# A change to a kernel

A Trainium2 kernel in raw Bass. Each change is traced through the code before it is run; then its result is given, and at the end why.

## The inputs

From the reference program:

~~~python
D_MODEL = 1024
BATCH = 1
SEQ = 512
DEPTH = 1
CHUNK = 64
EPS = 1e-6
FFN_DIM = 2816
GLA_HEADS = 4
GLA_DK = D_MODEL // 2
GLA_DV = D_MODEL
GLA_HK = GLA_DK // GLA_HEADS
GLA_HV = GLA_DV // GLA_HEADS
GLA_GK_RANK = 16
GLA_GATE_NORM = 16.0
SSM_D_INNER = 2 * D_MODEL
SSM_HEADDIM = 64
SSM_HEADS = SSM_D_INNER // SSM_HEADDIM
SSM_GROUPS = 8
SSM_HPG = SSM_HEADS // SSM_GROUPS
SSM_DSTATE = 128
SSM_CONV = 4
SSM_CONV_DIM = SSM_D_INNER + 2 * SSM_GROUPS * SSM_DSTATE
ATT_HEADS = 16
ATT_HD = D_MODEL // ATT_HEADS
ATT_W = ATT_HEADS * ATT_HD
ATT_LEFT_CHUNKS = 8
ATT_MAX_REL = 256
N_BRANCH = 3
IN_SIZES = (GLA_DK, GLA_DK, GLA_DV, GLA_DV, GLA_GK_RANK, SSM_D_INNER, SSM_CONV_DIM, SSM_HEADS, ATT_W, ATT_W, ATT_W, N_BRANCH * D_MODEL)
N_IN = sum(IN_SIZES)
kernel_name = 'hybrid_gla_ssd_chunkattn_macaron'
F32 = jnp.float32
~~~

The reference program's inputs, by name, type and shape:

~~~text
x: float32 [1, 512, 1024]
ffn1_norm: float32 [1, 1024]
ffn1_w_gate: float32 [1, 1024, 2816]
ffn1_w_up: float32 [1, 1024, 2816]
ffn1_w_down: float32 [1, 2816, 1024]
mix_norm: float32 [1, 1024]
w_in: float32 [1, 1024, 15408]
gla_w_gk: float32 [1, 16, 512]
gla_b_gk: float32 [1, 512]
gla_norm: float32 [1, 256]
ssm_conv_w: float32 [1, 4, 4096]
ssm_conv_b: float32 [1, 4096]
ssm_dt_bias: float32 [1, 32]
ssm_A_log: float32 [1, 32]
ssm_D: float32 [1, 32]
ssm_norm: float32 [1, 2048]
attn_rel_bias: float32 [1, 513, 16]
gate_bias: float32 [1, 3072]
w_branch_gla: float32 [1, 1024, 1024]
w_branch_ssm: float32 [1, 2048, 1024]
w_branch_attn: float32 [1, 1024, 1024]
w_out: float32 [1, 1024, 1024]
ffn2_norm: float32 [1, 1024]
ffn2_w_gate: float32 [1, 1024, 2816]
ffn2_w_up: float32 [1, 1024, 2816]
ffn2_w_down: float32 [1, 2816, 1024]
final_norm: float32 [1024]
~~~

## The kernel

This version passes the check below. Parts that the changes do not touch are left out, as marked.

~~~python
from contextlib import ExitStack
import numpy as np
import concourse.bass as bass
from concourse import mybir
F32 = mybir.dt.float32
F32R = mybir.dt.float32r
ALU = mybir.AluOpType
ACT = mybir.ActivationFunctionType
P = 128
T = 512
D = 1024
KT = D // P
FFN = 2816
FT = FFN // P
TT = T // P
CH = 64
NCH = T // CH
HG = 4
NG = 8
HPG = 4
HS = NG * HPG
NQ = 4
# ... lines 23 to 27 left out
SLAB = 1024
# ... lines 29 to 32 left out
N_SSM = N_SMALL + 1
N_MERGE1 = N_SSM + 6 * NG
N_GLA = N_MERGE1 + 3 * KT
N_ATT = N_GLA + 6 * HG
N_MERGE2 = N_ATT + 6 * NQ
N_OUT = N_MERGE2 + 4 * KT
N_FFN2 = N_OUT + KT
N_DOWN2 = N_FFN2 + 2 * FT
# ... lines 41 to 48 stand in the diff
NCST = C_DTB + HS
# ... lines 50 to 92 left out
def after(name, r, j=0):
    return PER[name] * (r + 1) + j + 1
def last(name, r):
    return PER[name] * (r + 1) + PER[name] if not isinstance(r, int) or r >= 0 else PER[name]
def build(nc, a, out):
    ctx = ExitStack()
    with ctx:
        def sb(name, shape, dt=F32, stack=None):
            return (stack or ctx).enter_context(nc.sbuf_tensor(name, shape, dt))
        h = sb("h", [P, KT, T])
        UH = sb("UH", [P, KT, T], F32R)
        UL = sb("UL", [P, KT, T], F32R)
# ... lines 105 to 108 left out
        half_gate_bias = sb("half_gate_bias", [P, 3 * KT])
# ... lines 110 to 115 left out
        LR = sb("LR", [16, T])
# ... lines 117 to 119 left out
        gconv = sb("gconv", [P, 20])
# ... lines 121 to 127 stand in the diff
        dump = sb("dump", [P, 256])
        r = ExitStack()
# ... lines 130 to 137 left out
        SH = sb("SH", [P, 2 * NG, T], F32R, r)
        SL = sb("SL", [P, 2 * NG, T], F32R, r)
        w = ExitStack()
        XT = sb("XT", [P, 2, T], F32, w)
        BT = sb("BT", [P, T], F32, w)
        CT = sb("CT", [P, T], F32, w)
# ... lines 144 to 158 left out
        Y = sb("Y", [P, TT, 256], F32, w)
        ss4 = sb("ss4", [P, TT], F32, w)
        w.close()
        r.close()
        r = ExitStack()
# ... lines 164 to 183 stand in the diff
        GTH = sb("GTH", [P, 2, T], F32, w)
        GA = sb("GA", [P, TT, CH], F32, w)
        GS = sb("GS", [P, NCH, 256], F32, w)
        GO = sb("GO", [P, TT, 256], F32, w)
# ... lines 188 to 198 stand in the diff
        mx = sb("mx", [P, TT], F32, w)
# ... lines 200 to 202 left out
        w.close()
# ... lines 204 to 210 stand in the diff
        I01 = ctx.enter_context(nc.psum_tensor("I01", [P, 2 * T], F32))
        I2 = ctx.enter_context(nc.psum_tensor("I2", [P, T], F32))
        I34 = ctx.enter_context(nc.psum_tensor("I34", [P, 2 * T], F32))
        sems = {}
        def sem(name):
            sems[name] = ctx.enter_context(nc.semaphore(name))
            return sems[name]
        slab_landed = [sem(f"slab_landed{s}") for s in range(RING)]
        split_hi, split_lo, slab_done = sem("split_hi"), sem("split_lo"), sem("slab_done")
        g_free = [sem(f"g_free{s}") for s in range(3)]
        gate_scaled, gate_ready, gate_rms, hid_ready, hh_ready, hl_ready = (
            sem("gate_scaled"), sem("gate_ready"), sem("gate_rms"), sem("hid_ready"), sem("hh_ready"), sem("hl_ready"))
        h_updated, squared, acc_updated = sem("h_updated"), sem("squared"), sem("acc_updated")
        acc_clear = sem("acc_clear")
        norm_sums, norm_var, norm_rstd, norm_diag, norm_bc = (
            sem("norm_sums"), sem("norm_var"), sem("norm_rstd"), sem("norm_diag"), sem("norm_bc"))
        ut_ready, uh_ready, ul_ready = sem("ut_ready"), sem("uh_ready"), sem("ul_ready")
        rms_ready, raw_read, raw_taps = sem("rms_ready"), sem("raw_read"), sem("raw_taps")
# ... lines 229 to 236 stand in the diff
        bias_landed = [sem(f"bias_landed{s}") for s in range(2)]
        bias_masked = sem("bias_masked")
        taps = sem("taps")
        for group in ROUND.values():
            for name in group:
# ... lines 242 to 248 stand in the diff
        def bc(ap, n):
# ... lines 250 to 274 left out
        def _(pool):
# ... lines 276 to 307 left out
            def gla(hd):
                pool.wait_ge(sems["gla_var"], after("gla_var", hd))
                inc(nc.gpsimd.tensor_tensor(rstd4[:], var4[:], minus_half[:], ALU.pow), "gla_rstd")
# ... lines 311 to 321 left out
            for m in range(KT):
                pool.wait_ge(uh_ready, 16 + m + 1)
                nc.gpsimd.tensor_tensor(UL[:, m, :], ut[:, m % 2, :], UH[:, m, :].bitcast(F32),
# ... lines 325 to 339 stand in the diff
        @block.tensor
        def _(pe):
            for name, k in ROUND["tensor"].items():
                pe.sem_inc(sems[name], k)
            mm = nc.tensor.matmul
            def need_slab(n):
                pe.wait_ge(split_lo, n.value + 1)
            def blocks(dst, n, k0, k1, RH, RL, begin, end):
                last_ins = None
                for which, (W, R) in enumerate(((WH, RH), (WH, RL), (WL, RH))):
                    for k in range(k0, k1):
                        last_ins = mm(dst, W[:, n.slot, (k - k0) * P:(k - k0 + 1) * P], R[:, k, :],
                                      start=begin and which == 0 and k == k0,
                                      stop=end and which == 2 and k == k1 - 1)
                return last_ins
            def fm(dst, n, RH, RL):
                need_slab(n)
                blocks(dst, n, 0, KT, RH, RL, True, True).then_inc(slab_done, 1)
# ... lines 358 to 400 left out
            def bank_free(wn):
                pe.wait_ge(g_free[wn.slot], wn.free)
# ... lines 403 to 460 left out
                pe.wait_ge(sems["ssm_lo"], last("ssm_lo", g - 1))
# ... lines 462 to 492 left out
            def ssm_intra():
                for c in range(NCH):
                    j, s = c // 2, half(c)
                    for rr in range(HPG):
                        ins = mm(I01[s, j * 256 + rr * CH:j * 256 + (rr + 1) * CH], M[s, j, rr, :],
                                 XDT[s, j, rr * CH:(rr + 1) * CH], start=True, stop=True)
                inc(ins, "intra_done")
            def ssm_inter(g):
                pe.wait_ge(sems["m_ready"], after("m_ready", g))
                pe.wait_ge(sems["ssm_chain"], last("ssm_chain", g))
                for c in range(NCH):
                    ins = mm(I34[half(c), (c // 2) * 256:(c // 2 + 1) * 256], CT[:, c * CH:(c + 1) * CH],
                             SS[:, c, :], start=True, stop=True)
                inc(ins, "inter_done")
            def turn_back(src, dst, ready, g, done):
                pe.wait_ge(sems[ready], last(ready, g))
                for f in range(2):
                    for j in range(TT):
                        ins = nc.tensor.transpose(dst[:, f * T + j * P:f * T + (j + 1) * P],
# ... lines 512 to 542 stand in the diff
            n, wn = At(N_SSM), At(W_SSM)
            bank_free(wn)
# ... lines 545 to 558 left out
            pe.wait_ge(dt_act, 6)
# ... lines 560 to 578 stand in the diff
                    ins = mm(I2[half(c), (c // 2) * CH:(c // 2 + 1) * CH], KH[:, c * CH:(c + 1) * CH],
                             QH[:, c * CH:(c + 1) * CH], start=True, stop=True)
                inc(ins, "gla_a_done")
                pe.wait_ge(sems["gla_lo"], last("gla_lo", hd - 1))
# ... lines 583 to 588 stand in the diff
                pe.wait_ge(sems["gla_o_ready"], last("gla_o_ready", hd - 1))
# ... lines 590 to 597 left out
            def gla_o(hd):
                pe.wait_ge(sems["gla_a_masked"], after("gla_a_masked", hd))
                pe.wait_ge(sems["gla_chain"], last("gla_chain", hd))
                pe.wait_ge(sems["gla_qt"], after("gla_qt", hd))
                for c in range(NCH):
                    j, s = c // 2, half(c)
                    dst = I01[s, j * 256:(j + 1) * 256]
# ... lines 605 to 627 stand in the diff
                    for t in range(4):
                        bank_read(At(W_ATT + 6 * q + t))
                    if q == 0:
                        pe.wait_ge(sems["gla_lo"], last("gla_lo", HG - 1))
# ... lines 632 to 638 stand in the diff
                pe.wait_ge(sems["att_p"], after("att_p", q, e))
# ... lines 640 to 664 left out
            def att_part(q, k):
# ... lines 666 to 671 left out
                else:
                    if k == 12:
# ... lines 674 to 705 stand in the diff
                fm(I01[:, (m % 2) * T:(m % 2 + 1) * T], At(N_OUT + m), MH, ML)
# ... lines 707 to 710 left out
        def _(act):
            for name, k in ROUND["scalar"].items():
# ... lines 713 to 719 stand in the diff
                if isinstance(n.value, int) and n.value >= N_SLABS:
                    return
                act.wait_ge(slab_landed[n.slot], 16 * n.turn + 16)
                if n.k >= RING:
                    act.wait_ge(slab_done, n.value - RING + 1)
                nc.scalar.copy(WH[:, n.slot, :], RAW[:, n.slot, :]).then_inc(split_hi, 1)
            def raw_hi(m, stage):
# ... lines 727 to 729 left out
                else:
# ... lines 731 to 740 stand in the diff
                    act.wait_ge(out_ready, m + 1)
                    act.dma_start(out[:, m, :], h[:, m, :]).then_inc(stored, 16)
                act.wait_ge(stored, 16 * KT)
            def ffn(f):
# ... lines 745 to 761 left out
                def down(m, n, t):
# ... lines 763 to 770 stand in the diff
                for m in (KT - 2, KT - 1):
                    down(m, At(nd + 3 * m), m % 2)
            def dt_exp():
                act.wait_ge(dt_dve, DT_ABS)
                A(dtw[:, 2, :], dtw[:, 1, :], ACT.Exp, scale=-1.0).then_inc(dt_act, 1)
                A(minus_a[:], cst[:, C_ALOG:C_ALOG + HS], ACT.Exp).then_inc(dt_act, 1)
# ... lines 777 to 824 left out
            def evict_hi(src, dstH, k0, scale, turned, g, name):
                act.wait_ge(sems[turned], last(turned, g))
                for f in range(2):
                    inc(A(dstH[:, bass.ds(k0 + f, 1), :].rearrange("p a t -> p (a t)"), src[:, f * T:(f + 1) * T],
# ... lines 829 to 840 stand in the diff
            hi(At(1))
# ... lines 842 to 855 left out
            def ssm_proj(p, n, wn, inner):
# ... lines 857 to 868 left out
                if inner is not None:
                    evict_hi(I01, SH, 2 * inner, ssm_norm_cols, "ssm_turned", inner, "ssm_hi")
            ssm_proj(0, At(N_SSM), At(W_SSM), None)
# ... lines 872 to 890 stand in the diff
                A(EX[:, 1, :], TB[:, 0, :], ACT.Exp, scale=-1 / GATE_NORM)
                A(EX[:, 2, :], BB[:, p, :], ACT.Exp, scale=1 / GATE_NORM)
# ... lines 893 to 902 left out
                    act.wait_ge(sems["gla_kt_turned"], after("gla_kt_turned", inner))
# ... lines 904 to 923 left out
            def gla_squares(hd):
                act.wait_ge(sems["gla_o_done"], after("gla_o_done", hd))
# ... lines 926 to 936 stand in the diff
# ... lines 937 to 939 left out
                act.dma_start(bias[0:CH, s, 0:T - CH], a["rel"][hd, 0:CH, 0:T - CH]).then_inc(bias_landed[s], 16)
                act.dma_start(bias[CH:P, s, :], a["rel"][hd, CH:P, :]).then_inc(bias_landed[s], 16)
            def att_out(q, t, n, wn):
# ... lines 943 to 949 stand in the diff
                    ins = nc.scalar.copy(dst, G[:, (wn + t).slot, :])
                ins.then_inc(g_free[(wn + t).slot], 1)
                hi(n + t + 3)
            def att_v(q, n, wn):
                act.wait_ge(slab_done, n.value + 6)
# ... lines 955 to 967 left out
            def att_pt(q, e):
# ... lines 969 to 980 stand in the diff
                    att_exp(q, e)
                    if 4 * q + e + 2 < 16:
# ... lines 983 to 1003 stand in the diff
                square(m, 2, m % 2)
# ... lines 1005 to 1007 left out
        def _(dve):
            for name, k in ROUND["vector"].items():
                dve.sem_inc(sems[name], k)
            dve.sem_inc(hid_ready, HID0)
# ... lines 1012 to 1018 stand in the diff
            def lo(n):
                if isinstance(n.value, int) and n.value >= N_SLABS:
                    return
                dve.wait_ge(split_hi, n.value + 1)
                V.tensor_tensor(WL[:, n.slot, :], RAW[:, n.slot, :], WH[:, n.slot, :].bitcast(F32),
                                ALU.subtract).then_inc(split_lo, 1)
# ... lines 1025 to 1154 left out
                dve.wait_ge(sems["ssm_lo"], last("ssm_lo", g - 1))
# ... lines 1156 to 1235 left out
                dve.wait_ge(sems["ssm_turned"], last("ssm_turned", g - 1))
# ... lines 1237 to 1251 left out
                    inc(V.tensor_scalar(Y[:, j, :], Y[:, j, :], rstd4[:, j:j + 1], None, ALU.mult), "ssm_scaled")
            def evict_lo(src, dH, dL, k0, scale, hi_name, g, name):
                for f in range(2):
# ... lines 1255 to 1274 stand in the diff
                            ALU.mult).then_inc(half_bias, 1)
            lo(At(0))
# ... lines 1277 to 1318 left out
            gla_norm_cols = [cst[:, C_GN + f:C_GN + f + 1] for f in range(2)]
            ssm_proj(0, At(N_SSM), At(W_SSM), None)
            with dve.Fori(0, NG - 1) as i:
                taps_n[0] = 0
# ... lines 1323 to 1353 stand in the diff
                                       ALU.subtract).then_inc(gk_dve, 1)
                k += 1
                dve.wait_ge(gk_dve, k)
# ... lines 1357 to 1362 stand in the diff
                dve.wait_ge(sems["gla_exp"], last("gla_exp", p - 1))
                b3 = chunks(BB[:, p, :])
# ... lines 1365 to 1380 left out
                dve.wait_ge(sems["gla_kt_turned"], last("gla_kt_turned", p - 1))
# ... lines 1382 to 1384 left out
                dve.wait_ge(sems["gla_o_ready"], last("gla_o_ready", p - 1))
# ... lines 1386 to 1405 left out
            def gla_out(hd):
                dve.wait_ge(sems["gla_squares"], last("gla_squares", hd))
                inc(V.tensor_scalar(var4[:], gss4[:], 4.0 / 256, 4 * EPS, ALU.mult, ALU.add), "gla_var")
                dve.wait_ge(sems["gla_rstd"], last("gla_rstd", hd))
                dve.wait_ge(sems["gla_turned"], last("gla_turned", hd - 1))
                for j in range(TT):
                    inc(V.scalar_tensor_tensor(GO[:, j, :], I01[:, j * 256:(j + 1) * 256], rstd4[:, j:j + 1],
# ... lines 1413 to 1422 stand in the diff
                dve.wait_ge(sems["att_s"], after("att_s", q, e))
# ... lines 1424 to 1435 left out
            def att_rest(q, e):
# ... lines 1437 to 1446 left out
                dve.wait_ge(sems["att_pv"], after("att_pv", q, e))
# ... lines 1448 to 1479 stand in the diff
                residual(m, 2, At(N_OUT + m), m % 2, 1.0)
# ... lines 1481 to 1485 left out
            for m in range(KT):
                V.scalar_tensor_tensor(h[:, m, :], h[:, m, :], cst[:, C_NF + m:C_NF + m + 1], I34[:, 0:T],
# ... lines 1488 to 1494 stand in the diff
def fm_slabs(w):
    k = w.shape[0] // P
    return np.ascontiguousarray(w.reshape(k, P, -1, P).transpose(2, 1, 0, 3)).reshape(-1, P, k * P)
# ... lines 1498 to 1503 left out
    for c, (k0, k1) in enumerate(DOWN_K):
        out[:, c, :, 0:(k1 - k0) * P] = t[:, :, k0 * P:k1 * P]
    return out.reshape(-1, P, SLAB)
def interleave(*parts):
    return np.concatenate(parts, axis=1).reshape(-1, P, SLAB)
def lay_out(i):
# ... lines 1510 to 1516 left out
    gate = fm_slabs(gates).reshape(3, KT, 1, P, SLAB)
    def rounds(s, n):
        return s.reshape(n, -1, P, SLAB)
# ... lines 1520 to 1535 stand in the diff
    ]
# ... lines 1537 to 1574 left out
~~~

## The check

Each version is built for the chip and then run in the instruction-level simulator with its race detector on. The run must end, and the outputs must be finite and agree with the reference within bounds. A version can fail by a data race, a semaphore race, a deadlock, NaN or inf, wrong values, a read of memory that it has not written, or a refusal by the build. The simulator fills memory that was never written with NaN and refuses most reads of bytes that still belong to an earlier tile.

## Change 1, to the kernel above

~~~diff
--- before.py
+++ after.py
@@ -41,8 +41,11 @@
 N_SLABS = N_DOWN2 + 3 * KT
 DOWN_K = ((0, 8), (8, 15), (15, 22))
 W_SSM = 1
-W_GLA = W_SSM + 6 * NG
+W_MERGE1 = W_SSM + 6 * NG
+W_GLA = W_MERGE1 + 2 * KT
 W_ATT = W_GLA + 6 * HG
+W_MERGE2 = W_ATT + 6 * NQ
+MERGE2_HEAD = ((0, 0), (0, 1), (0, 2), (1, 0), (1, 1), (0, 3), (1, 2), (1, 3))
 C_N1, C_NM, C_N2, C_NF, C_GN, C_GB, C_GATE, C_CONV, C_GRP = 0, 8, 16, 24, 32, 34, 38, 64, 224
 C_ALOG = C_GRP + 6 * NG
 C_DTB = C_ALOG + HS
@@ -121,7 +124,7 @@
         ggrp = sb("ggrp", [P, 6])
         gsc = sb("gsc", [P, 24, HPG])
         minus_a = sb("minus_a", [P, HS])
-        ut = sb("ut", [P, 2, T])
+        ut = sb("ut", [P, 3, T])
         gate_th = ut
         WGK = sb("WGK", [16, 512])
         rms = sb("rms", [P, T])
@@ -164,20 +167,6 @@
         GH = sb("GH", [P, KT, T], F32R, r)
         GL = sb("GL", [P, KT, T], F32R, r)
         w = ExitStack()
-        BB = sb("BB", [P, HG, T], F32, w)
-        EX = sb("EX", [P, 4, T], F32, w)
-        TB = sb("TB", [P, 2, T], F32, w)
-        QR = sb("QR", [P, T], F32, w)
-        QH = sb("QH", [P, T], F32, w)
-        QT = sb("QT", [P, T], F32, w)
-        KH = sb("KH", [P, T], F32, w)
-        KT_ = sb("KT_", [P, T], F32, w)
-        RM = sb("RM", [P, T], F32, w)
-        w.close()
-        AH = sb("AH", [P, KT, T], F32R, r)
-        AL = sb("AL", [P, KT, T], F32R, r)
-        merged = sb("merged", [P, KT, T], F32, r)
-        w = ExitStack()
         KK = sb("KK", [P, TT, P], F32, w)
         GV = sb("GV", [P, TT, 256], F32, w)
         GR = sb("GR", [P, TT, 256], F32, w)
@@ -188,11 +177,28 @@
         EL = sb("EL", [P, NCH], F32, w)
         gss4 = sb("gss4", [P, TT], F32, w)
         w.close()
+        AH = sb("AH", [P, KT, T], F32R, r)
+        AL = sb("AL", [P, KT, T], F32R, r)
+        merged = sb("merged", [P, KT, T], F32, r)
         w = ExitStack()
-        AQ = sb("AQ", [P, 2, 2, T], F32, w)
-        AK = sb("AK", [P, 2, 2, T], F32, w)
+        BB = sb("BB", [P, HG, T], F32, w)
+        EX = sb("EX", [P, 4, T], F32, w)
+        TB = sb("TB", [P, 2, T], F32, w)
+        RM = sb("RM", [P, T], F32, w)
+        QR = sb("QR", [P, T], F32, w)
+        QT = sb("QT", [P, T], F32, w)
+        QH = sb("QH", [P, T], F32, w)
+        KH = sb("KH", [P, T], F32, w)
+        KT_ = sb("KT_", [P, T], F32, w)
+        w.close()
+        w = ExitStack()
+        AQ, AK = [None, None], [None, None]
+        AQ[0] = sb("AQ0", [P, 2, T], F32, w)
+        AK[0] = sb("AK0", [P, 2, T], F32, w)
         AV = sb("AV", [P, TT, 256], F32, w)
         bias = sb("bias", [P, 2, T], F32, w)
+        AQ[1] = sb("AQ1", [P, 2, T], F32, w)
+        AK[1] = sb("AK1", [P, 2, T], F32, w)
         PR = sb("PR", [P, 1280], F32, w)
         PT = sb("PT", [P, 1280], F32, w)
         AO = sb("AO", [P, TT, 256], F32, w)
@@ -204,7 +210,6 @@
         w = ExitStack()
         MH = sb("MH", [P, KT, T], F32R, w)
         ML = sb("ML", [P, KT, T], F32R, w)
-        MT = sb("MT", [P, 2, T], F32, w)
         w.close()
         r.close()
         G = ctx.enter_context(nc.psum_tensor("G", [P, 3, T], F32))
@@ -229,8 +234,7 @@
         x_landed = [sem(f"x_landed{s}") for s in range(KT // 2)]
         cst_landed, wgk_landed = sem("cst_landed"), sem("wgk_landed")
         consts, half_bias, lr_ready = sem("consts"), sem("half_bias"), sem("lr_ready")
-        m_gate, m_y, m_sum, m_final, mh_ready, ml_ready = (
-            sem("m_gate"), sem("m_y"), sem("m_sum"), sem("m_final"), sem("mh_ready"), sem("ml_ready"))
+        m_sum, m_final, mh_ready, ml_ready = sem("m_sum"), sem("m_final"), sem("mh_ready"), sem("ml_ready")
         out_ready, stored = sem("out_ready"), sem("stored")
         dt_act, dt_dve, dt_pe = sem("dt_act"), sem("dt_dve"), sem("dt_pe")
         gk_act, gk_dve, gk_pe, gk_pool = sem("gk_act"), sem("gk_dve"), sem("gk_pe"), sem("gk_pool")
@@ -242,7 +246,7 @@
                 sem(name)
         def inc(ins, name):
             return ins.then_inc(sems[name], 1)
-        HID0, GATE0, RES0, PAIR0 = 2, 1, 2, 1
+        HID0, GATE0, RES0 = 2, 1, 2
         def update(c):
             bank, k = c % 2, c // 2 % 2
             return (I01, I34)[c // 4][:, bank * T + k * 256:bank * T + (k + 1) * 256]
@@ -325,15 +329,17 @@
                                         ALU.subtract).then_inc(ul_ready, 1)
             with pool.Fori(0, NG) as i:
                 ssm(i)
-            pool.wait_ge(m_y, PAIR0 + KT)
+            pool.wait_ge(sems["ssm_lo"], last("ssm_lo", NG - 1))
             nc.gpsimd.memset(RM[:], 1.0).then_inc(gk_pool, 1)
             pool.wait_ge(gk_pool, 1)
             nc.gpsimd.memset(RM[:].rearrange("p (c t) -> p c t", t=CH)[:, :, 0:1], 0.0).then_inc(gk_pool, 1)
-            for hd in range(HG):
+            for hd in range(HG - 1):
                 gla(hd)
-            pool.wait_ge(sems["gla_turned"], last("gla_turned", HG - 1))
+            k_last = At(W_GLA + 6 * (HG - 1) + 3)
+            pool.wait_ge(g_free[k_last.slot], k_last.read)
             for s in range(2):
                 nc.gpsimd.memset(bias[0:CH, s, T - CH:T], MASKED).then_inc(bias_masked, 1)
+            gla(HG - 1)
             norm(2)
             ffn(1)
             norm(3)
@@ -512,31 +518,29 @@
                                                   src[:, j, f * P:(f + 1) * P], ident[:])
                 inc(ins, done)
             def project(n, wn, kinds, between):
-                t = 0
+                t = u = 0
                 for kind in kinds:
                     if kind == "fm":
                         bank_free(wn + t)
                         fm(G[:, (wn + t).slot, :], n + t, UH, UL)
-                        t += 1
+                        between.get(u, lambda: None)()
+                        t, u = t + 1, u + 1
                     else:
                         bank_free(wn + t)
                         bank_free(wn + t + 1)
                         for j in range(TT):
                             tm_tile(n + t, wn + t, j)
-                        t += 2
-                    if t in between:
-                        between[t]()
-            def merge(b_slabs, n, q, RH, RL, k_slabs):
-                pe.wait_ge(m_gate, PAIR0 + q)
-                fm(I01[:, 0:T], n, UH, UL)
-                pe.wait_ge(m_y, PAIR0 + q)
-                for s in range(k_slabs):
-                    need_slab(n + 1 + s)
-                    m_dst = I01[:, T:2 * T]
-                    nn = n + 1 + s
-                    blocks_off(m_dst, nn, s * KT, RH, RL, s == 0, s == k_slabs - 1).then_inc(slab_done, 1)
-            def blocks_off(dst, n, k0, RH, RL, begin, end):
-                return blocks(dst, n, k0, k0 + KT, RH, RL, begin, end)
+                            between.get(u + j, lambda: None)()
+                        t, u = t + 2, u + 4
+            def output(n, wn, RH, RL):
+                bank_free(wn)
+                fm(G[:, wn.slot, :], n, RH, RL)
+            def output_half(n, wn, half_no):
+                if half_no == 0:
+                    bank_free(wn)
+                need_slab(n)
+                blocks(G[:, wn.slot, :], n, half_no * KT, half_no * KT + KT, SH, SL, half_no == 0,
+                       half_no == 1).then_inc(slab_done, 1)
             ffn(0)
             fm_fresh(G[:, 0, :], At(N_SMALL), 1)
             norm_total(1)
@@ -560,19 +564,35 @@
             SSM_KINDS = ("fm", "fm", "fm", "fm", "tm")
             with pe.Fori(0, NG - 1) as i:
                 project(At(N_SSM + 6, i, 6), At(W_SSM + 6, i, 6), SSM_KINDS, {
-                    1: lambda: ssm_turn(i), 2: lambda: ssm_cb_u(i), 4: lambda: (ssm_inter(i), ssm_intra()),
-                    6: lambda: turn_back(Y, I01, "ssm_scaled", i, "ssm_turned")})
+                    0: lambda: ssm_turn(i), 1: lambda: ssm_cb_u(i), 3: lambda: (ssm_inter(i), ssm_intra()),
+                    7: lambda: turn_back(Y, I01, "ssm_scaled", i, "ssm_turned")})
             g = NG - 1
+            n, wn = At(N_MERGE1), At(W_MERGE1)
             ssm_turn(g)
+            output(n, wn, UH, UL)
             ssm_cb_u(g)
+            output_half(n + 1, wn + 1, 0)
             ssm_inter(g)
             ssm_intra()
+            output(n + 2, wn + 2, UH, UL)
             turn_back(Y, I01, "ssm_scaled", g, "ssm_turned")
+            output_half(n + 3, wn + 3, 0)
             pe.wait_ge(sems["ssm_lo"], last("ssm_lo", NG - 1))
-            with pe.Fori(0, KT // 2) as i:
-                for t in range(2):
-                    merge(1, At(N_MERGE1 + 3 * t, i, 6), 2 * i + t, SH, SL, 2)
-            def gla_a_u(hd):
+            pe.wait_ge(lr_ready, 1)
+            pe.wait_ge(wgk_landed, 16)
+            for hd in range(HG):
+                dst = (I01[:, 0:T], I01[:, T:], I34[:, 0:T], I34[:, T:])[hd]
+                ins = mm(dst, WGK[:, hd * P:(hd + 1) * P], LR[:], start=True, stop=True)
+            ins.then_inc(gk_pe, 1)
+            output_half(n + 4, wn + 1, 1)
+            output_half(n + 5, wn + 3, 1)
+            with pe.Fori(0, 2) as i:
+                for t in range(3):
+                    n, wn = At(N_MERGE1 + 6 + 3 * t, i, 9), At(W_MERGE1 + 4 + 2 * t, i, 6)
+                    output(n, wn, UH, UL)
+                    output_half(n + 1, wn + 1, 0)
+                    output_half(n + 2, wn + 1, 1)
+            def gla_a(hd):
                 pe.wait_ge(sems["gla_qh"], after("gla_qh", hd))
                 bank_read(At(W_GLA + 6 * hd + 3))
                 for c in range(NCH):
@@ -583,6 +603,7 @@
                 for j in range(TT):
                     ins = nc.tensor.transpose(I34[:, j * P:(j + 1) * P], KT_[:, j * P:(j + 1) * P], ident[:])
                 inc(ins, "gla_kt_turned")
+            def gla_u(hd):
                 pe.wait_ge(sems["gla_kt_copied"], after("gla_kt_copied", hd))
                 for s in range(2):
                     bank_read(At(W_GLA + 6 * hd + 1 + s))
@@ -605,23 +626,13 @@
                     mm(dst, GA[s, j, :], GV[s, j, :], start=True, stop=False)
                     ins = mm(dst, QT[:, c * CH:(c + 1) * CH], GS[:, c, :], start=False, stop=True)
                 inc(ins, "gla_o_done")
-            pe.wait_ge(m_y, PAIR0 + KT)
-            pe.wait_ge(wgk_landed, 16)
-            for hd in range(HG):
-                dst = (I01[:, 0:T], I01[:, T:], I34[:, 0:T], I34[:, T:])[hd]
-                ins = mm(dst, WGK[:, hd * P:(hd + 1) * P], LR[:], start=True, stop=True)
-            ins.then_inc(gk_pe, 1)
             GLA_KINDS = ("fm", "tm", "fm", "tm")
             project(At(N_GLA), At(W_GLA), GLA_KINDS, {})
             pe.wait_ge(gk_dve, GK_EVICTED)
             for hd in range(HG - 1):
                 project(At(N_GLA + 6 * (hd + 1)), At(W_GLA + 6 * (hd + 1)), GLA_KINDS, {
-                    1: lambda: gla_a_u(hd), 3: lambda: gla_o(hd),
-                    6: lambda: turn_back(GO, I34, "gla_o_ready", hd, "gla_turned")})
-            hd = HG - 1
-            gla_a_u(hd)
-            gla_o(hd)
-            turn_back(GO, I34, "gla_o_ready", hd, "gla_turned")
+                    0: lambda: gla_a(hd), 1: lambda: gla_u(hd), 5: lambda: gla_o(hd),
+                    8: lambda: turn_back(GO, I34, "gla_o_ready", hd, "gla_turned")})
             def att_s(q, e):
                 f, s, par = e // 2, slice(CH * (e % 2), CH * (e % 2) + CH), q % 2
                 if e == 0:
@@ -632,7 +643,7 @@
                 pe.wait_ge(sems["att_o"], after("att_o", q, e - 1))
                 for i in (3, 2, 0, 1):
                     dst = {3: I01[:, 0:512], 2: I01[:, 512:896], 0: I01[:, 896:1024], 1: I2[:, 0:256]}[i]
-                    ins = mm(dst, AQ[s, par, f, i * P:(i + 1) * P], AK[s, par, f, 0:(i + 1) * P],
+                    ins = mm(dst, AQ[par][s, f, i * P:(i + 1) * P], AK[par][s, f, 0:(i + 1) * P],
                              start=True, stop=True)
                 inc(ins, "att_s")
             def att_turn(q, e):
@@ -674,32 +685,44 @@
                         bank_free(wn + 4)
                         bank_free(wn + 5)
                     tm_tile(n + 4, wn + 4, k - 12)
+            hd = HG - 1
+            gla_a(hd)
             for k in range(16):
                 att_part(0, k)
+                if k == 1:
+                    gla_u(hd)
+                if k == 6:
+                    gla_o(hd)
+                if k == 12:
+                    turn_back(GO, I34, "gla_o_ready", hd, "gla_turned")
+            def merge2_part(nt, kind, n, wn):
+                output(n, wn, *((UH, UL), (GH, GL), (UH, UL), (AH, AL))[kind])
+            def merge2_head(k):
+                merge2_part(*MERGE2_HEAD[k], At(N_MERGE2 + k), At(W_MERGE2 + k))
             for q in range(NQ):
+                more = q + 1 < NQ
                 for e in range(4):
                     att_s(q, e)
-                    if q + 1 < NQ:
+                    if more:
                         att_part(q + 1, 4 * e)
                         att_part(q + 1, 4 * e + 1)
+                    else:
+                        merge2_head(e)
                     att_turn(q, e)
-                    if q + 1 < NQ:
+                    if more:
                         att_part(q + 1, 4 * e + 2)
                     att_pv(q, e)
-                    if q + 1 < NQ:
+                    if more:
                         att_part(q + 1, 4 * e + 3)
+                if not more:
+                    merge2_head(4)
                 turn_back(AO, I34, "att_o", q, "att_o_turned")
             pe.wait_ge(sems["att_lo"], last("att_lo", NQ - 1))
-            def merge2(nt, n):
-                merge(0, n, KT + 2 * nt, GH, GL, 1)
-                merge(2, n + 2, KT + 2 * nt + 1, AH, AL, 1)
+            for k in range(5, 8):
+                merge2_head(k)
             with pe.Fori(0, 2) as i:
-                for t in range(3):
-                    merge2(3 * i + t, At(N_MERGE2 + 4 * t, i, 12))
-            for nt in (6, 7):
-                merge2(nt, At(N_MERGE2 + 4 * nt))
-            pe.wait_ge(m_y, PAIR0 + 3 * KT)
-            pe.wait_ge(m_gate, PAIR0 + 3 * KT)
+                for k in range(12):
+                    merge2_part(None, k % 4, At(N_MERGE2 + 8 + k, i, 12), At(W_MERGE2 + 8 + k, i, 12))
             pe.wait_ge(ml_ready, KT)
             for m in range(KT):
                 pe.wait_ge(h_updated, 8 + m + 1)
@@ -713,7 +736,6 @@
                 act.sem_inc(sems[name], k)
             for bank in range(3):
                 act.sem_inc(g_free[bank], 1)
-            act.sem_inc(m_gate, PAIR0)
             act.wait_ge(cst_landed, 16)
             A = nc.scalar.activation
             def hi(n):
@@ -731,10 +753,11 @@
                     act.wait_ge(h_updated, RES0 + 8 * (k - 1) + m + 1)
                 A(UH[:, bass.ds(m, 1), :].rearrange("p a t -> p (a t)"), h[:, bass.ds(m, 1), :].rearrange("p a t -> p (a t)"),
                   ACT.Copy, scale=cst[:, bass.ds((C_N1, C_NM, C_N2)[k] + m, 1)]).then_inc(uh_ready, 1)
-            def square(m, k, slot):
-                if k:
-                    act.wait_ge(h_updated, RES0 + 8 * (k - 1) + m + 1)
-                act.wait_ge(acc_updated, 8 * k + m + 1)
+            def square(m, k, slot, wait=True):
+                if wait:
+                    act.wait_ge(acc_updated, 8 * k + m + 1)
+                    if k:
+                        act.wait_ge(h_updated, RES0 + 8 * (k - 1) + m + 1)
                 A(sq[:, slot, :], h[:, bass.ds(m, 1), :].rearrange("p a t -> p (a t)"), ACT.Square).then_inc(squared, 1)
             def store():
                 for m in range(KT):
@@ -763,8 +786,9 @@
                     for c in range(3):
                         hi(n + 3 + c)
                     if f == 0:
+                        act.wait_ge(acc_updated, 8 + m + 1)
                         raw_hi(m, 1)
-                    square(m, 1 if f == 0 else 3, t)
+                    square(m, 1 if f == 0 else 3, t, f == 1)
                 with act.Fori(0, KT // 2 - 1) as i:
                     for t in range(2):
                         down(2 * i + t, At(nd + 3 * t, i, 6), t)
@@ -829,12 +853,10 @@
                           ACT.Copy, scale=scale[f]), name)
             ssm_norm_cols = [ggrp[:, f:f + 1] for f in range(2)]
             gla_norm_cols = [cst[:, C_GN + f:C_GN + f + 1] for f in range(2)]
-            def merge_gate(q, slot, n, gate_col, n_ahead):
+            def gate_tanh(wn, slot, n, col):
                 act.wait_ge(slab_done, n.value + 1)
-                A(gate_th[:, slot, :], I01[:, 0:T], ACT.Tanh, bias=half_gate_bias[:, bass.ds(gate_col, 1)],
-                  scale=0.5).then_inc(m_gate, 1)
-                for s in range(n_ahead):
-                    hi(n + 3 + s)
+                A(gate_th[:, slot, :], G[:, wn.slot, :], ACT.Tanh, bias=half_gate_bias[:, bass.ds(col, 1)],
+                  scale=0.5).then_inc(g_free[wn.slot], 1)
             hi(At(0))
             for m in range(KT):
                 raw_hi(m, 0)
@@ -872,19 +894,32 @@
             with act.Fori(0, NG - 1) as i:
                 ssm_proj(i + 1, At(N_SSM + 6, i, 6), At(W_SSM + 6, i, 6), i)
             g = NG - 1
+            n, wn = At(N_MERGE1), At(W_MERGE1)
             ssm_copy_exp(g)
+            gate_tanh(wn, 0, n, KT)
+            hi(n + 3)
+            hi(n + 4)
+            gate_tanh(wn + 2, 1, n + 2, KT + 1)
+            hi(n + 5)
             ssm_squares(g)
             evict_hi(I01, SH, 2 * g, ssm_norm_cols, "ssm_turned", g, "ssm_hi")
-            with act.Fori(0, KT // 2) as i:
-                for t in range(2):
-                    merge_gate(2 * i + t, t, At(N_MERGE1 + 3 * t, i, 6), KT + 2 * i + t, 3)
+            for s in (6, 7, 8):
+                hi(n + s)
             act.preload_act_table_set("natural_log_exp_and_others")
             for hd in range(HG):
-                act.wait_ge(gk_dve, 1 + 2 * (hd + 1))
+                act.wait_ge(gk_dve, 2 * (hd + 1))
                 A(EX[:, hd, :], EX[:, hd, :], ACT.Exp, scale=-1.0).then_inc(gk_act, 1)
                 act.wait_ge(gk_act, 2 * hd + 1)
                 A(EX[:, hd, :], EX[:, hd, :], ACT.Ln, bias=1.0).then_inc(gk_act, 1)
             act.preload_act_table_set("exp_and_others")
+            with act.Fori(0, 2) as i:
+                for t in range(3):
+                    n, wn = At(N_MERGE1 + 6 + 3 * t, i, 9), At(W_MERGE1 + 4 + 2 * t, i, 6)
+                    used = wn + (-3)
+                    act.wait_ge(g_free[used.slot], used.read)
+                    gate_tanh(wn, (2 + t) % 3, n, KT + 3 * i + t + 2)
+                    for s in (3, 4, 5):
+                        hi(n + s)
             def gla_exps(p):
                 act.wait_ge(sems["gla_t"], last("gla_t", p))
                 A(EX[:, 0, :], TB[:, 0, :], ACT.Exp, scale=1 / GATE_NORM)
@@ -926,11 +961,6 @@
                 squares(lambda j: I01[:, j * 256:(j + 1) * 256], gss4, "gla_squares", hd)
             for p in range(HG):
                 gla_proj(p, At(N_GLA + 6 * p), At(W_GLA + 6 * p), p - 1 if p else None)
-            hd = HG - 1
-            act.wait_ge(sems["gla_kt_turned"], after("gla_kt_turned", hd))
-            inc(nc.scalar.copy(KK[:].rearrange("p j c -> p (j c)"), I34[:, 0:T]), "gla_kt_copied")
-            gla_squares(hd)
-            evict_hi(I34, GH, 2 * hd, gla_norm_cols, "gla_turned", hd, "gla_hi")
             def load_bias(hd):
                 s = hd % 2
                 if hd >= 2:
@@ -943,7 +973,7 @@
                 act.wait_ge(slab_done, n.value + t + 1)
                 par, kind, f = q % 2, t % 2, t // 2
                 act.wait_ge(sems["att_pv"], last("att_pv", q - 2) if q >= 2 else PER["att_pv"])
-                dst = (AQ, AK)[kind][:, par, f, :]
+                dst = (AQ, AK)[kind][par][:, f, :]
                 if kind == 0:
                     ins = nc.scalar.mul(dst, G[:, (wn + t).slot, :], ATT_SCALE)
                 else:
@@ -969,12 +999,32 @@
                 act.wait_ge(sems["att_turned"], after("att_turned", q, e))
                 act.wait_ge(sems["att_pv"], after("att_pv", q, e - 1))
                 inc(nc.scalar.copy(PT[:, 0:T], I34[:, 0:T]), "att_pt_a")
+            hd = HG - 1
+            n, wn = At(N_ATT), At(W_ATT)
+            act.wait_ge(sems["gla_kt_turned"], after("gla_kt_turned", hd))
+            inc(nc.scalar.copy(KK[:].rearrange("p j c -> p (j c)"), I34[:, 0:T]), "gla_kt_copied")
             load_bias(0)
             load_bias(1)
-            n, wn = At(N_ATT), At(W_ATT)
-            for t in range(4):
-                att_out(0, t, n, wn)
+            att_out(0, 0, n, wn)
+            att_out(0, 1, n, wn)
+            gla_squares(hd)
+            att_out(0, 2, n, wn)
+            att_out(0, 3, n, wn)
+            evict_hi(I34, GH, 2 * hd, gla_norm_cols, "gla_turned", hd, "gla_hi")
             att_v(0, n, wn)
+            def merge2_part(nt, kind, n, wn):
+                if kind in (0, 2):
+                    if not isinstance(nt, int) or nt:
+                        act.wait_ge(m_final if kind else m_sum, nt)
+                    gate_tanh(wn, kind // 2, n, kind * KT + nt)
+                hi(n + 3)
+                if kind == 3:
+                    act.wait_ge(m_final, nt + 1)
+                    A(MH[:, bass.ds(nt, 1), :].rearrange("p a t -> p (a t)"),
+                      merged[:, bass.ds(nt, 1), :].rearrange("p a t -> p (a t)"), ACT.Copy,
+                      scale=0.5).then_inc(mh_ready, 1)
+            def merge2_head(k):
+                merge2_part(*MERGE2_HEAD[k], At(N_MERGE2 + k), At(W_MERGE2 + k))
             for q in range(NQ):
                 n, wn = At(N_ATT + 6 * (q + 1)), At(W_ATT + 6 * (q + 1))
                 for e in range(4):
@@ -983,21 +1033,19 @@
                         load_bias(4 * q + e + 2)
                     if q + 1 < NQ:
                         att_out(q + 1, e, n, wn)
+                    else:
+                        merge2_head(e)
                     att_pt(q, e)
                 if q + 1 < NQ:
                     att_v(q + 1, n, wn)
+                else:
+                    merge2_head(4)
                 evict_hi(I34, AH, 2 * q, (1.0, 1.0), "att_o_turned", q, "att_hi")
-            def merge2(nt, n):
-                for b, o in ((0, 0), (2, 2)):
-                    merge_gate(None, o // 2, n + o, b * KT + nt, 2)
-                act.wait_ge(m_final, nt + 1)
-                A(MH[:, bass.ds(nt, 1), :].rearrange("p a t -> p (a t)"),
-                  merged[:, bass.ds(nt, 1), :].rearrange("p a t -> p (a t)"), ACT.Copy, scale=0.5).then_inc(mh_ready, 1)
+            for k in range(5, 8):
+                merge2_head(k)
             with act.Fori(0, 2) as i:
-                for t in range(3):
-                    merge2(3 * i + t, At(N_MERGE2 + 4 * t, i, 12))
-            for nt in (6, 7):
-                merge2(nt, At(N_MERGE2 + 4 * nt))
+                for k in range(12):
+                    merge2_part(3 * i + k // 4 + 2, k % 4, At(N_MERGE2 + 8 + k, i, 12), At(W_MERGE2 + 8 + k, i, 12))
             for m in range(KT):
                 hi(At(N_OUT + m + 3))
                 raw_hi(m, 3)
@@ -1012,7 +1060,6 @@
             dve.sem_inc(gate_scaled, GATE0)
             dve.sem_inc(h_updated, RES0)
             dve.sem_inc(acc_updated, RES0)
-            dve.sem_inc(m_y, PAIR0)
             V = nc.vector
             def tile_of(ap, k):
                 return ap[:, bass.ds(k, 1), :].rearrange("p a t -> p (a t)")
@@ -1255,20 +1302,29 @@
                     dve.wait_ge(sems[hi_name], after(hi_name, g, f))
                     inc(V.scalar_tensor_tensor(tile_of(dL, k0 + f), src[:, f * T:(f + 1) * T], scale[f],
                                                tile_of(dH, k0 + f).bitcast(F32), ALU.mult, ALU.subtract), name)
-            def merge_y(q, slot, n, nt, first_branch, last_branch, b):
-                dve.wait_ge(m_gate, PAIR0 + q + 1)
+            def take_output(wn, gate_wn, n, slot, nt):
+                dve.wait_ge(g_free[gate_wn.slot], gate_wn.read)
                 dve.wait_ge(slab_done, n.value + 1)
-                if b == 1:
-                    V.scalar_tensor_tensor(tile_of(merged, nt), gate_th[:, slot, :], 1.0, I01[:, T:2 * T],
-                                           ALU.add, ALU.mult).then_inc(m_y, 1)
-                    return
-                V.scalar_tensor_tensor(MT[:, slot, :], gate_th[:, slot, :], 1.0, I01[:, T:2 * T],
-                                       ALU.add, ALU.mult).then_inc(m_y, 1)
-                dve.wait_ge(m_y, PAIR0 + q + 1)
-                if last_branch:
-                    dve.wait_ge(m_sum, nt + 1)
-                V.tensor_tensor(tile_of(merged, nt), tile_of(merged, nt), MT[:, slot, :],
-                                ALU.add).then_inc(m_final if last_branch else m_sum, 1)
+                dst = gate_th[:, slot, :] if nt is None else tile_of(merged, nt)
+                V.scalar_tensor_tensor(dst, gate_th[:, slot, :], 1.0, G[:, wn.slot, :],
+                                       ALU.add, ALU.mult).then_inc(g_free[wn.slot], 1)
+            def merge2_part(nt, kind, n, wn, gate_wn):
+                if kind in (1, 3):
+                    take_output(wn, gate_wn, n, kind // 2, None)
+                    dve.wait_ge(g_free[wn.slot], wn.read)
+                    if kind == 3:
+                        dve.wait_ge(m_sum, nt + 1)
+                    V.tensor_tensor(tile_of(merged, nt), tile_of(merged, nt), gate_th[:, kind // 2, :],
+                                    ALU.add).then_inc(m_final if kind == 3 else m_sum, 1)
+                lo(n + 3)
+                if kind == 3:
+                    dve.wait_ge(mh_ready, nt + 1)
+                    V.scalar_tensor_tensor(tile_of(ML, nt), tile_of(merged, nt), 0.5, tile_of(MH, nt).bitcast(F32),
+                                           ALU.mult, ALU.subtract).then_inc(ml_ready, 1)
+            def merge2_head(k):
+                nt, kind = MERGE2_HEAD[k]
+                gate = MERGE2_HEAD.index((nt, kind - kind % 2))
+                merge2_part(nt, kind, At(N_MERGE2 + k), At(W_MERGE2 + k), At(W_MERGE2 + gate))
             clear_acc(0)
             dve.wait_ge(cst_landed, 16)
             V.tensor_scalar(half_gate_bias[:], cst[:, C_GATE:C_GATE + 3 * KT], 0.5, None,
@@ -1323,31 +1379,39 @@
                 taps_base[0] = lambda k: 8 * i + 8 + k
                 ssm_proj(i + 1, At(N_SSM + 6, i, 6), At(W_SSM + 6, i, 6), i)
             g = NG - 1
+            n, wn = At(N_MERGE1), At(W_MERGE1)
             group_consts(g)
             ssm_x(g)
+            lo(n + 3)
             ssm_m(g)
             ssm_chain(g)
+            lo(n + 4)
+            lo(n + 5)
             ssm_y(g)
             ssm_scale(g)
             evict_lo(I01, SH, SL, 2 * g, ssm_norm_cols, "ssm_hi", g, "ssm_lo")
-            with dve.Fori(0, KT // 2) as i:
-                for t in range(2):
-                    n = At(N_MERGE1 + 3 * t, i, 6)
-                    lo(n + 3)
-                    lo(n + 4)
-                    merge_y(2 * i + t, t, n + 2, 2 * i + t, True, True, 1)
-                    lo(n + 5)
+            lo(n + 6)
+            take_output(wn + 1, wn, n + 4, 0, 0)
+            lo(n + 7)
+            take_output(wn + 3, wn + 2, n + 5, 1, 1)
+            lo(n + 8)
             dve.wait_ge(gk_pe, 1)
-            dve.wait_ge(gk_pool, 2)
-            V.memset(GS[:, 0, :], 0.0).then_inc(gk_dve, 1)
             for hd in range(HG):
                 src = (I01[:, 0:T], I01[:, T:], I34[:, 0:T], I34[:, T:])[hd]
                 V.tensor_scalar(BB[:, hd, :], src, cst[:, C_GB + hd:C_GB + hd + 1], None, ALU.add).then_inc(gk_dve, 1)
-                dve.wait_ge(gk_dve, 1 + 2 * hd + 1)
+                dve.wait_ge(gk_dve, 2 * hd + 1)
                 V.scalar_tensor_tensor(EX[:, hd, :], BB[:, hd, :], -1.0, BB[:, hd, :], ALU.mult,
                                        ALU.max).then_inc(gk_dve, 1)
-            k = 1 + 2 * HG
+            with dve.Fori(0, 2) as i:
+                for t in range(3):
+                    n, wn = At(N_MERGE1 + 6 + 3 * t, i, 9), At(W_MERGE1 + 4 + 2 * t, i, 6)
+                    lo(n + 3)
+                    lo(n + 4)
+                    take_output(wn + 1, wn, n + 2, (2 + t) % 3, 3 * i + t + 2)
+                    lo(n + 5)
+            k = 2 * HG
             assert k == GK_EVICTED
+            dve.wait_ge(gk_pool, 2)
             for hd in range(HG):
                 dve.wait_ge(gk_act, 2 * hd + 2)
                 V.scalar_tensor_tensor(TB[:, hd % 2, :], BB[:, hd, :], 0.0, EX[:, hd, :], ALU.min,
@@ -1357,6 +1421,7 @@
                 V.tensor_tensor_scan(BB[:, hd, :], RM[:], TB[:, hd % 2, :], 0.0, ALU.mult, ALU.add).then_inc(gk_dve, 1)
                 k += 1
                 dve.wait_ge(gk_dve, k)
+            V.memset(GS[:, 0, :], 0.0).then_inc(gk_dve, 1)
             def chunks(ap):
                 return ap.rearrange("p (c t) -> p c t", t=CH)
             def gla_proj(p, n, wn, inner):
@@ -1413,10 +1478,6 @@
                                                GR[:, j, :], ALU.mult, ALU.mult), "gla_o_ready")
             for p in range(HG):
                 gla_proj(p, At(N_GLA + 6 * p), At(W_GLA + 6 * p), p - 1 if p else None)
-            hd = HG - 1
-            gla_a_chain(hd)
-            gla_out(hd)
-            evict_lo(I34, GH, GL, 2 * hd, gla_norm_cols, "gla_hi", hd, "gla_lo")
             def att_score(q, e):
                 hd = 4 * q + e
                 s = hd % 2
@@ -1448,32 +1509,37 @@
                 inc(V.tensor_tensor(AO[:, :, e * CH:(e + 1) * CH],
                                     I01[:, 0:256].rearrange("p (j c) -> p j c", c=CH), bc(rc[:], CH), ALU.mult),
                     "att_o")
-            for s in range(6):
-                lo(At(N_ATT + 3 + s))
+            hd = HG - 1
+            gla_a_chain(hd)
+            lo(At(N_ATT + 3))
+            lo(At(N_ATT + 4))
+            gla_out(hd)
+            lo(At(N_ATT + 5))
+            lo(At(N_ATT + 6))
+            evict_lo(I34, GH, GL, 2 * hd, gla_norm_cols, "gla_hi", hd, "gla_lo")
+            lo(At(N_ATT + 7))
+            lo(At(N_ATT + 8))
             for q in range(NQ):
                 n = At(N_ATT + 6 * (q + 1))
                 for e in range(4):
                     att_score(q, e)
                     if q + 1 < NQ:
                         lo(n + e + 3)
+                    else:
+                        merge2_head(e)
                     att_rest(q, e)
                 if q + 1 < NQ:
                     lo(n + 7)
                     lo(n + 8)
+                else:
+                    merge2_head(4)
                 evict_lo(I34, AH, AL, 2 * q, (1.0, 1.0), "att_hi", q, "att_lo")
-            def merge2(nt, n):
-                for b, o in ((0, 0), (2, 2)):
-                    lo(n + o + 3)
-                    merge_y(KT + 2 * nt + o // 2, o // 2, n + o + 1, nt, None, b == 2, b)
-                    lo(n + o + 4)
-                dve.wait_ge(mh_ready, nt + 1)
-                V.scalar_tensor_tensor(tile_of(ML, nt), tile_of(merged, nt), 0.5, tile_of(MH, nt).bitcast(F32),
-                                       ALU.mult, ALU.subtract).then_inc(ml_ready, 1)
+            for k in range(5, 8):
+                merge2_head(k)
             with dve.Fori(0, 2) as i:
-                for t in range(3):
-                    merge2(3 * i + t, At(N_MERGE2 + 4 * t, i, 12))
-            for nt in (6, 7):
-                merge2(nt, At(N_MERGE2 + 4 * nt))
+                for k in range(12):
+                    wn = At(W_MERGE2 + 8 + k, i, 12)
+                    merge2_part(3 * i + k // 4 + 2, k % 4, At(N_MERGE2 + 8 + k, i, 12), wn, wn + (-(k % 2)))
             clear_acc(2)
             for m in range(KT):
                 lo(At(N_OUT + m + 3))
@@ -1488,7 +1554,7 @@
                                        ALU.mult, ALU.mult).then_inc(out_ready, 1)
 N_CONSTS = 10
 DT_ABS, DA_READY = 2, 18
-GK_EVICTED = 9
+GK_EVICTED = 2 * HG
 P_OFF = {3: 0, 2: 512, 0: 896, 1: 1024}
 PT_OFF = {0: 0, 1: 512, 3: 896, 2: 1024}
 MAX_REL = 256
@@ -1520,16 +1586,20 @@
     xb = fm_slabs(xbc)
     aq_s, ak_s = rounds(fm_slabs(aq), NQ), rounds(fm_slabs(ak), NQ)
     ws = fm_slabs(i["w_branch_ssm"][0]).reshape(KT, P, 2, SLAB).transpose(0, 2, 1, 3)
+    merge1 = interleave(gate[1], ws)
+    merge1[:6] = merge1[[0, 1, 3, 4, 2, 5]]
+    merge2 = interleave(gate[0], rounds(fm_slabs(i["w_branch_gla"][0]), KT), gate[2],
+                        rounds(fm_slabs(i["w_branch_attn"][0]), KT))
+    merge2[:8] = merge2[[4 * nt + kind for nt, kind in MERGE2_HEAD]]
     stream = [
         interleave(rounds(fm_slabs(i["ffn1_w_gate"][0]), FT), rounds(fm_slabs(i["ffn1_w_up"][0]), FT)),
         down_slabs(i["ffn1_w_down"][0]),
         fm_slabs(small),
         interleave(rounds(xb[0:16], NG), rounds(xb[16:24], NG), rounds(xb[24:32], NG), rounds(tm_slabs(z), NG)),
-        interleave(gate[1], ws),
+        merge1,
         interleave(rounds(fm_slabs(q), HG), rounds(tm_slabs(v), HG), rounds(fm_slabs(k), HG), rounds(tm_slabs(r), HG)),
         interleave(aq_s[:, 0:1], ak_s[:, 0:1], aq_s[:, 1:2], ak_s[:, 1:2], rounds(tm_slabs(av), NQ)),
-        interleave(gate[0], rounds(fm_slabs(i["w_branch_gla"][0]), KT), gate[2],
-                   rounds(fm_slabs(i["w_branch_attn"][0]), KT)),
+        merge2,
         fm_slabs(i["w_out"][0]),
         interleave(rounds(fm_slabs(i["ffn2_w_gate"][0]), FT), rounds(fm_slabs(i["ffn2_w_up"][0]), FT)),
         down_slabs(i["ffn2_w_down"][0]),
~~~

### Trace

1. Hunks in order.
- Constants: W_MERGE1 = 49, W_GLA = 65, W_ATT = 89, W_MERGE2 = 113, plus MERGE2_HEAD.
- ut/gate_th grows from 2 to 3 slots (+2 KiB).
- SBUF order: KK..gss4 now lie under AH/AL. BB..KT_ come after merged, and the attention buffers lie over BB..KT_. AQ/AK are split by parity, and MT is gone.
- Semaphores m_gate, m_y and PAIR0 are removed; g_free takes their work.
- Pool: RM memset waits on ssm_lo, bias memset waits on K of head 3, and gla(3) comes last.
- PE: project counts units u; output/output_half use G; merge1 head, gk matmuls, gla_a/gla_u split, head 3 inside att_part, merge2 head inside q = 3.
- ACT and DVE: matching orders; square waits move; gk_dve counts shift by one; GS memset moves.
- Host: merge1 and merge2 slabs are reordered.

2. Slab order. interleave gives gate0, ws0a, ws0b, gate1, ws1a, ws1b. `[[0, 1, 3, 4, 2, 5]]` gives gate0, ws0a, gate1, ws1a, ws0b, ws1b. PE runs output(n), half0(n+1), output(n+2), half0(n+3), half1(n+4 into wn+1), half1(n+5 into wn+3). These match. For merge2, `4 * nt + kind` follows MERGE2_HEAD, and the eight entries cover tiles 0 and 1 exactly. The loops cover six tiles each: merge1 n = +6+3t step 9, last 21, whose look-ahead ends at 26; merge2 n = +8+k step 12.

3. G banks. Every W index needs one g_free increment. Gates get it from gate_tanh and products from take_output. wn = 49 is bank 1, 50 bank 2, 51 bank 0, 52 bank 1. Does an open half-group lose its bits? Product 0 stays open in bank 2 while gate1 starts in bank 0 and product 1 in bank 1. The Trainium skill's PSUM page limits a first matmul's clearing to its own 2 KiB bank, so the open sum survives. Half 0 reads SH[:, 0:8], groups 0 to 3, already covered by `pe.wait_ge(sems["ssm_lo"], last("ssm_lo", g - 1))`. Half 1 comes after the wait for NG - 1.

4. Does the merge1 head cycle? ACT: copy_exp, tanh(wn) after slab n, hi(n+3), hi(n+4) after slab n+1, tanh(wn+2) after slab n+2, hi(n+5), squares. PE reaches slab n+1 after cb_u, whose visible inputs precede it. It reaches n+2 after inter/intra, which need ssm_m and ssm_chain. DVE does those before lo(n+5). lo(n+4) needs hi(n+4), which needs only n+1. Later, hi(n+7) needs slab n+4, which PE runs after ssm_lo and the gk matmuls. DVE has already run evict_lo. No cycle appears.

5. gate_th slots. Merge1 loop t=0 writes slot 2, t=1 slot 0 after W+3 (tile 1) is read, t=2 slot 1 after W+5 (tile 2). At i=1, t=0 writes slot 2 after W+7 (tile 3), and tile 2 used slot 2. DVE program order with g_free.read covers each. In merge2, gate (1,0) waits m_sum >= 1 and gate (1,2) waits m_final >= 1, each incremented by the last reader of that slot.

6. SBUF overlays, with r's base at 0. SH is 0-32 KiB, SL 32-64. GH/GL 0-32, AH/AL 32-64, merged 64-80, BB 80-88, EX 88-96, TB 96-100, RM 100-102, QR 102-104, then QT, QH, KH, KT_ to 112. Can BB be filled while merge1 still reads SL? BB is now past SL, so yes. Merged lies on XT and its neighbours. Its first write follows evict_lo, which follows ssm_turned. RM's memset waits for the last ssm_lo.

7. GLA buffers lie on SL. The GS memset now follows DVE's merge1 loop, whose last take_output waited on the last product slab, so all SL reads are over. GV/GR copies wait on GLA slabs, later still on PE. Does a GS[:, 0] reader see the zeros? PE reads it after gla_chain of head 0, incremented by later DVE work. DVE itself waits `gla_exp`, which ACT produces after DVE's gla_t, itself after the memset on a strict FIFO.

8. gk counts. gk_dve is 2hd+1 then 2hd+2, and ACT waits 2(hd+1). GK_EVICTED = 8 marks all of I01/I34 evicted. PE waits for it before gla_a(0), and merge1's loop uses only G. RM is protected by `dve.wait_ge(gk_pool, 2)`.

9. Head 3 beside attention q = 0. AQ[0]/AK[0] cover BB. AK0[:, 1] covers BB[:, 3]: att_out(0,3) waits for slab N_ATT+3, after gla_a(3) with its bank_read of K, so DVE is finished with BB[:, 3]. bias covers EX[:, 2:4]. Pool waits `k_last.read`, and the DMAs wait gla_kt_turned 3. AV covers EX[:, 0:2], later. The lines that multiply K by EX are left out. QT, read by gla_o(3), lies under PR, first written after att_s(0,0), later on PE. GO is read at k=12, before any AL write.

10. Orders there. ACT runs att_out 0 and 1 (hi +3, +4), squares after gla_o at k=6, att_out 2 and 3, then evict after turn_back at k=12. k=12 needs slabs +4 and +5. lo(+5) follows gla_out, which needs only squares. Banks wn+4 and wn+5 are freed by att_out 1 and 2. It closes.

11. GLA rounds. Units: q 0, v 1-4, k 5, r 6-9. gla_o now follows k, and turn_back comes before r's last tile. K needs hi/lo(n+3) and q's bank, none of which should need gla_o. That order stands in left-out lines, so a small doubt remains. SSM keys 0, 1, 3, 7 equal the old places.

12. Merge2 head in q = 3. k=0 to 4 use kinds 0-2, no MH. Banks 113, 114, 115 are freed by att_out(3,3) and att_v(3); 116 by the gate, 117 by DVE. MH lies over AQ0, AK0, AV and bias, but its first write is k=5, after m_final 1, hence after att_lo. Tanh sits in the same table set as exp.

13. End. The removed m_y/m_gate waits before N_OUT protected I01. Merge2 no longer touches I01, its attention reads end before att_lo, and ml_ready KT follows every G read. square with wait=False is preceded by the acc_updated wait and by raw_hi's h_updated wait.

14. Space. The attention peak keeps its size and ut adds 2 KiB; the total cannot be formed from the printed lines.

15. Weighing. No fault is found. The riskiest new accesses are the bias memset over EX, closed by `pool.wait_ge(g_free[k_last.slot], k_last.read)`, and gla_o after k, which rests on unseen order. The forecast is a pass, with deadlock or space as the leftover risks.

Verdict before the run: it passes the check (chance of passing: 80 in 100).

### Result

The version passed the check.

## Why change 1 passed

A near version deadlocked:

~~~text
DeadlockException: Deadlock detected!
simulate(): machine quiescent with 13 timeline(s) still parked — deadlock:
  Core 0: DVE waits for ACT, ACT waits for PL, PL waits for DVE.
  The program has branches, so an instruction said to be still to come may never run.
  Core 0: DVE is stuck at I-8532 (TensorTensor, kernel.py:1067): split_hi (Sem103) is 168 and must be >= 169. ACT I-6515 (TensorCopy, kernel.py:746) would add 1, but comes 7 instructions after I-6505, where ACT is stuck; 68 more instructions would add to it.
[cut]
~~~

From that version to this one:

~~~diff
--- before.py
+++ after.py
@@ -334,5 +334,5 @@
             pool.wait_ge(gk_pool, 1)
             nc.gpsimd.memset(RM[:].rearrange("p (c t) -> p c t", t=CH)[:, :, 0:1], 0.0).then_inc(gk_pool, 1)
-            for hd in range(HG):
+            for hd in range(HG - 1):
                 gla(hd)
             k_last = At(W_GLA + 6 * (HG - 1) + 3)
@@ -340,4 +340,5 @@
             for s in range(2):
                 nc.gpsimd.memset(bias[0:CH, s, T - CH:T], MASKED).then_inc(bias_masked, 1)
+            gla(HG - 1)
             norm(2)
             ffn(1)
@@ -753,8 +754,9 @@
                 A(UH[:, bass.ds(m, 1), :].rearrange("p a t -> p (a t)"), h[:, bass.ds(m, 1), :].rearrange("p a t -> p (a t)"),
                   ACT.Copy, scale=cst[:, bass.ds((C_N1, C_NM, C_N2)[k] + m, 1)]).then_inc(uh_ready, 1)
-            def square(m, k, slot):
-                if k:
-                    act.wait_ge(h_updated, RES0 + 8 * (k - 1) + m + 1)
-                act.wait_ge(acc_updated, 8 * k + m + 1)
+            def square(m, k, slot, wait=True):
+                if wait:
+                    act.wait_ge(acc_updated, 8 * k + m + 1)
+                    if k:
+                        act.wait_ge(h_updated, RES0 + 8 * (k - 1) + m + 1)
                 A(sq[:, slot, :], h[:, bass.ds(m, 1), :].rearrange("p a t -> p (a t)"), ACT.Square).then_inc(squared, 1)
             def store():
@@ -785,6 +787,7 @@
                         hi(n + 3 + c)
                     if f == 0:
+                        act.wait_ge(acc_updated, 8 + m + 1)
                         raw_hi(m, 1)
-                    square(m, 1 if f == 0 else 3, t)
+                    square(m, 1 if f == 0 else 3, t, f == 1)
                 with act.Fori(0, KT // 2 - 1) as i:
                     for t in range(2):
~~~

The order of Pool's last GLA head against the bias memsets is where the version could most easily have stopped.

ACT now runs `load_bias(0)` and `load_bias(1)` before `att_out(0, 0, n, wn)`, whose last call is `hi(n + t + 3)`, slab N_ATT+3. DVE calls `lo(At(N_ATT + 3))` before `gla_out(hd)` for head 3. Pool's `gla` waits for `gla_var`, and `gla_out` is what increments it.

In the near version `for hd in range(HG)` put `gla(3)` before the memsets that increment `bias_masked`. From the constants, N_ATT is 44 + 24 + 1 + 48 + 24 + 24 = 165. Slab 168 is therefore N_ATT+3, and its `lo` needs `split_hi` 169, which is the message's count. DVE waited for ACT's `hi`, ACT for Pool, and Pool for DVE's `gla_var`.

ACT's wait is likely for `bias_masked` inside `load_bias`; its line is left out, and for ACT's wait the message as printed names no semaphore.

Here `for hd in range(HG - 1)` and the later `gla(HG - 1)` let the memsets run once `k_last.read` is met, which does not need `gla_out(3)`. The deciding rule comes from the code and the message: before an in-order queue waits on its peers, it must issue what they need to reach the increment it waits for.

On a chip. No chip run of this version is shown, and a pass in the simulator leaves that open.

The trace in hindsight. No step closed the real risk. Step 1 noted that "gla(3) comes last", and step 9 used `k_last.read` only for the overlay of bias on EX.

Step 10 checked the queue orders without Pool. Its words "gla_out, which needs only squares" are false: `gla_out` also waits for `gla_rstd`, which Pool increments, and for `gla_turned` of the head before. DVE's wait for `gla_rstd` is not itself an edge of the near version's cycle, where DVE stopped earlier, at `lo(At(N_ATT + 3))`; the cycle's edge from Pool to DVE is Pool's own wait for `gla_var`.

Steps 9 and 11 rested on left-out lines, as they said. Step 6's base offset did too, since the allocations just before SH are not printed. The pass settles step 11's doubt about `gla_o` after K, and step 14's about space, for the build and simulator only.

To carry over. When a helper queue's work (here Pool's memsets) is moved next to a wait on another engine, list for every engine what it must issue before each wait, including the helper, and look for a cycle through all of them.
